# A change to a kernel

A Trainium2 kernel in Tile for eight cores. Each change is traced through the code before it is run; then its result is given, and at the end why.

## The inputs

From the reference program:

~~~python
D_MODEL = 1024
BATCH = 1
SEQ = 512
DEPTH = 2
GRID_W = 64
CTX_LEN = 256
N_MIXERS = 3
EPS = 1e-6
POOL_WINDOWS = (2, 4, 8, 16)
POOL_GROUPS = 4
POOL_GW = D_MODEL // POOL_GROUPS
HEAD_DIM = 128
N_HEADS = D_MODEL // HEAD_DIM
N_KV_HEADS = N_HEADS // 2
QKV_WIDTH = (N_HEADS + 2 * N_KV_HEADS) * HEAD_DIM
ROPE_BASE = 10000.0
Q_BLOCK = 128
CHUNK = 128
GMLP_HALF = 2 * D_MODEL
GMLP_GROUPS = 8
GMLP_GW = GMLP_HALF // GMLP_GROUPS
D_FF = 4 * D_MODEL
kernel_name = "hybrid_pool_gqa_gmlp_dit_block"
_drawn_inputs = setup_float32
def setup_float32(seed: int = 0) -> dict:
    key = jax.random.key(0)
    ks = jax.random.split(key, 24)
    f32 = jnp.float32
    D = D_MODEL
    nP, nA, nG = n_layers_of(0), n_layers_of(1), n_layers_of(2)
    def nrm(k, shape, s):
        return jax.random.normal(k, shape, f32) * s
    return {
        "x": nrm(ks[0], (BATCH, SEQ, D), 1.0),
        "c": nrm(ks[1], (BATCH, D), 1.0),
        "ctx": nrm(ks[2], (BATCH, CTX_LEN, D), 1.0),
        "c_ctx": nrm(ks[3], (D,), 1.0),
        "ada_w": nrm(ks[4], (DEPTH, D, 6 * D), 0.5 * D ** -0.5),
        "ada_b": nrm(ks[5], (DEPTH, 6 * D), 0.02),
        "norm_g": 1.0 + nrm(ks[6], (DEPTH, 2, D), 0.02),
        "mlp_w1": nrm(ks[7], (DEPTH, D, D_FF), D ** -0.5),
        "mlp_w2": nrm(ks[8], (DEPTH, D_FF, D), D_FF ** -0.5),
        "pool_w": nrm(ks[9], (nP, POOL_GROUPS, POOL_GW, POOL_GW), POOL_GW ** -0.5),
        "pool_scale": 1.0 + nrm(ks[10], (nP, D), 0.02),
        "attn_w_qkv": nrm(ks[11], (nA, D, QKV_WIDTH), D ** -0.5),
        "attn_w_o": nrm(ks[12], (nA, N_HEADS * HEAD_DIM, D), (N_HEADS * HEAD_DIM) ** -0.5),
        "attn_q_g": 1.0 + nrm(ks[13], (nA, HEAD_DIM), 0.02),
        "attn_k_g": 1.0 + nrm(ks[14], (nA, HEAD_DIM), 0.02),
        "gm_w_in": nrm(ks[15], (nG, D, 2 * GMLP_HALF), D ** -0.5),
        "gm_ln_g": 1.0 + nrm(ks[16], (nG, GMLP_HALF), 0.02),
        "gm_ln_b": nrm(ks[17], (nG, GMLP_HALF), 0.02),
        "gm_ws": nrm(ks[18], (nG, GMLP_GROUPS, CHUNK, CHUNK), CHUNK ** -0.5),
        "gm_bs": nrm(ks[19], (nG, GMLP_GROUPS, CHUNK), 0.02),
        "gm_w_out": nrm(ks[20], (nG, GMLP_HALF, D), GMLP_HALF ** -0.5),
        "final_g": 1.0 + nrm(ks[21], (D,), 0.02),
    }
def setup_float32(seed=0):
    import zlib
    import numpy as np
    out = dict(_drawn_inputs(seed))
    spreads = {}
    factors = {'ctx': 5.938,
     'norm_g': 4.136,
     'pool_scale': 8.0,
     'attn_q_g': 26.809,
     'attn_k_g': 28.134,
     'final_g': 7.471}
    for name, (base, spread) in spreads.items():
        noise = np.random.default_rng([zlib.crc32(name.encode()), seed]).standard_normal(out[name].shape)
        drawn = base * np.exp(spread * noise) if base else spread * noise
        out[name] = __import__('jax').numpy.asarray(drawn.astype(out[name].dtype))
    for name, factor in factors.items():
        out[name] = (out[name] * factor).astype(out[name].dtype)
    return out
def setup_inputs():
    return {k: jnp.asarray(v).astype(jnp.bfloat16) for k, v in setup_float32(0).items()}
~~~

## The kernel

This version passes the check below.

~~~python
import numpy as np
import concourse.bass as bass
from concourse import mybir
from concourse.expressions import smax, smin
from concourse.masks import make_identity
F32 = mybir.dt.float32
BF16 = mybir.dt.bfloat16
F16 = mybir.dt.float16
ALU = mybir.AluOpType
ACT = mybir.ActivationFunctionType
AX = mybir.AxisListType
EPS = 1e-6
SEMS = 30
WINDOWS = (2, 4, 8, 16)
def input_shard_spec():
    X = ("core_a", "core_b", "hbm")
    return {
        "ada_w": (None, None, X),
        "ada_b": (None, X),
        "mlp_w1": (None, None, X),
        "mlp_w2": (None, X, None),
        "attn_w_o": (None, X, None),
    }
def pool_table():
    tab = np.zeros((8, 128, 5, 96), np.float32)
    for core in range(8):
        for length, own, halo, row0, col0 in ((512, 64, 80, 0, 0), (256, 32, 48, 80, 64)):
            start = min(max(own * core - 8, 0), length - halo)
            for i in range(own):
                pos = own * core + i
                for g, win in enumerate(WINDOWS):
                    lo, hi = max(pos - win // 2, 0), min(pos + win - win // 2, length)
                    tab[core, row0 + lo - start : row0 + hi - start, g, col0 + i] = 1.0 / (hi - lo)
                    tab[core, row0 + pos - start, g, col0 + i] -= 1.0
                tab[core, row0 + pos - start, 4, col0 + i] = 1.0
    return tab.astype(np.float16).reshape(8 * 128, 5 * 96)
def rope_table():
    pos = np.arange(512).reshape(8, 2, 32).transpose(1, 0, 2).reshape(-1)
    inv = 10000.0 ** (-np.arange(0, 64, 2, dtype=np.float64) / 64)
    ang_r, ang_c = inv[:, None] * (pos // 64)[None], inv[:, None] * (pos % 64)[None]
    cos = np.concatenate([np.cos(ang_r)] * 2 + [np.cos(ang_c)] * 2)
    sin = np.concatenate([np.sin(ang_r)] * 2 + [np.sin(ang_c)] * 2)
    rot = np.zeros((128, 128))
    for base in (0, 64):
        for i in range(32):
            rot[base + 32 + i, base + i] = -1.0
            rot[base + i, base + 32 + i] = 1.0
    return np.concatenate([cos, sin, rot], 1).astype(np.float16)
def kernel(tc, ins, outs):
    nc = tc.nc
    out = outs[0]
    ptab_d = nc.inline_tensor(pool_table(), name="pool_table")
    rtab_d = nc.inline_tensor(rope_table(), name="rope_table")
    with (
        tc.sbuf_pool(name="const", bufs=1) as cp,
        tc.sbuf_pool(name="work", bufs=1) as wp,
        tc.sbuf_pool(name="rot", bufs=2) as rp,
        tc.psum_pool(name="ps", bufs=4) as pp,
        tc.psum_pool(name="ps2", bufs=2) as pp2,
    ):
        VAR = (0, 0, 1)
        def psum(name):
            return pp.tile([128, 512], F32, name=name, tag="one")
        def psum2(name):
            return pp2.tile([128, 2, 512], F32, name=name, tag="two")
        def kt(ps, n):
            return ps[:, 0 : 8 * n].rearrange("p (k t) -> p k t", k=8)
        def const(shape, dt, name, tag=None):
            return cp.tile(shape, dt, name=name, **({"tag": tag} if tag else {}))
        mods = [const([128, 48, 2], F32, f"mods{l}") for l in range(2)]
        m_all = [const([128, 8, 8, 16], F16, f"m0_all{s}") for s in range(2)]
        m_all += [const([128, 8, 8, 32], F16, f"m0_all{s}") for s in (2, 3)]
        m1_all = [const([128, 8, 8, 16], F16, f"m1_all{t}") for t in range(4)]
        a_all = [const([128, 8, 8, 32], F16, f"a_all{s}") for s in range(3)]
        rcv = [const([128, 8, 256], BF16, f"rcv{s}") for s in range(3)]
        rcvo = [const([128, 8, 128], BF16, f"rcvo{t}") for t in range(4)]
        rcv1 = [const([128, 8, 128], BF16, f"rcv1{t}") for t in range(3)]
        rcv1 += [const([128, 8, 64], BF16, f"rcv13{h}") for h in range(2)]
        fin = const([112, 8, 1024], BF16, "fin")
        finv = [fin[32 * t : 32 * t + 16] for t in range(4)]
        shared = [t[:] for t in (*mods, *m_all, *m1_all, *a_all, *rcv, *rcvo, *rcv1)] + finv
        adaw = [const([128, 8, 768], BF16, f"adaw{l}", f"aw{l}") for l in range(2)]
        w1 = [const([128, 8, 512], BF16, "w1_0", "wa")]
        w2 = [const([128, 4, 1024], BF16, "w2_0", "wb")]
        wo = const([128, 1024], BF16, "wo")
        rtab = const([128, 1152], F16, "rtab")
        poolw = const([128, 4, 2, 256], BF16, "poolw")
        idb = const([128, 128], BF16, "idb")
        idh = const([128, 128], F16, "idh")
        ones = const([128, 128], BF16, "ones")
        ones_h = const([128, 128], BF16, "ones_h")
        epst = const([128, 1], F32, "epst")
        S1 = const([16, 128], BF16, "S1")
        S2 = const([52, 128], BF16, "S2")
        S3 = const([10, 128], BF16, "S3")
        xt = const([128, 1024], BF16, "xt")
        ptab = const([128, 5, 96], F16, "ptab")
        def rsqrt_eps(dst, src):
            nc.scalar.activation(dst, src, ACT.Ln, bias=epst[:])
            nc.scalar.activation(dst, dst, ACT.Exp, scale=-0.5)
        with (
            tc.collective(replica_groups=[list(range(8))], shared_outs=shared, sems=SEMS) as cc,
            tc.manual_schedule(),
        ):
            sems = list(cc.sems)
            def bcast(dst, src, **kw):
                sem = sems.pop(0)
                inc = cc.remote_dma_broadcast_einops(dst, src, remote_sem=sem, **kw)
                return lambda full: cc.wait_inc(sem, inc, acquire=[full])
            def gather(dst, src):
                bcast(dst[:].rearrange("p r k t -> p r (k t)"), src[:].rearrange("p k t -> p (k t)"),
                      repeat="R p f -> S p R f")(dst[:])
            def scatter(dst, src):
                bcast(dst[:], src[:].rearrange("p s d t -> p s (d t)"), rearrange="R p S f -> S p R f")(dst[:])
            def gate(t):
                nc.gpsimd.memset(t, 0.0)
            vecsrc = lambda ap: ap.rearrange("(a b) -> a b", b=128)
            adasrc = [ins["ada_w"][l, :, :].rearrange("(k p) n -> p k n", p=128) for l in range(2)]
            nc.scalar.dma_start(out=S1[0:8, :], in_=vecsrc(ins["c"][0, :]))
            nc.scalar.dma_start(out=S1[8:16, :], in_=vecsrc(ins["c_ctx"][:]))
            nc.scalar.preload_act_table_set("natural_log_exp_and_others")
            for kk in range(3):
                nc.sync.dma_start(out=adaw[0][:, 2 * kk : 2 * kk + 2, :], in_=adasrc[0][:, 2 * kk : 2 * kk + 2, :])
            nc.scalar.dma_start(out=S2[0:12, :], in_=ins["ada_b"][:, :].rearrange("l (a b) -> (l a) b", b=128))
            nc.vector.memset(epst[:], EPS)
            nc.vector.memset(ones[:], 1.0 / 1024)
            nc.vector.memset(ones_h[:], 1.0 / 128)
            make_identity(nc, idb[:])
            nc.vector.tensor_copy(idh[:], idb[:])
            pid = nc.gpsimd.partition_id()
            s_lat = smin(smax(pid * 64 - 8, 0), 432)
            s_ctx = smin(smax(pid * 32 - 8, 0), 208)
            nc.gpsimd.dma_start(out=xt[0:80, :], in_=ins["x"][0, bass.ds(s_lat, 80), :])
            nc.gpsimd.dma_start(out=xt[80:128, :], in_=ins["ctx"][0, bass.ds(s_ctx, 48), :])
            nc.gpsimd.dma_start(out=adaw[0][:, 6:8, :], in_=adasrc[0][:, 6:8, :])
            nc.gpsimd.dma_start(out=ptab[:].rearrange("p a b -> p (a b)"), in_=ptab_d[bass.ds(pid * 128, 128), :])
            nc.gpsimd.dma_start(out=poolw[:], in_=ins["pool_w"][0, :, :, :].rearrange("g (k p) d -> p g k d", p=128))
            pc = pp.tile([128, 16], BF16, name="pc", tag="one")
            nc.tensor.transpose(pc[:], S1[:], idb[0:16, 0:16])
            cv = const([128, 16], F32, "cv")
            nc.vector.tensor_copy(cv[:], pc[:])
            ex = wp.tile([128, 16], F32, name="ex")
            nc.scalar.activation(ex[:], cv[:], ACT.Exp, scale=-1.0)
            nc.scalar.dma_start(out=S2[12:44, :], in_=ins["norm_g"][:, :, :].rearrange("l i (a b) -> (l i a) b", b=128))
            nc.scalar.dma_start(out=S2[44:52, :], in_=vecsrc(ins["pool_scale"][0, :]))
            nc.vector.tensor_scalar(ex[:], ex[:], 1.0, None, ALU.add)
            nc.vector.reciprocal(ex[:], ex[:])
            sil = wp.tile([128, 16], F32, name="sil")
            nc.vector.tensor_tensor(sil[:], cv[:], ex[:], ALU.mult)
            s4 = const([128, 8, 4], BF16, "s4")
            silv = sil[:].rearrange("p (v k) -> p k v", v=2)
            nc.vector.tensor_copy(s4[:, :, 0:2], silv)
            nc.vector.tensor_tensor(s4[:, :, 2:4], silv, s4[:, :, 0:2], ALU.subtract)
            def ada_mm(l, ps, pieces):
                for q in pieces:
                    for j in range(6):
                        for k in (2 * q, 2 * q + 1):
                            nc.tensor.matmul(
                                ps[:, 24 * q + 4 * j : 24 * q + 4 * j + 4],
                                adaw[l][:, k, 128 * j : 128 * j + 128], s4[:, k, :],
                                start=k == 2 * q, stop=k == 2 * q + 1,
                            )
            def ada_out(l, ps):
                tmp = wp.tile([128, 6, 2], F32, name=f"mt{l}")
                nc.vector.tensor_reduce(
                    tmp[:], ps[:, 0:96].rearrange("p (q j h v) -> p j v q h", q=4, j=6, h=2), AX.XY, ALU.add
                )
                md = const([128, 6, 2], F32, f"md{l}")
                nc.vector.tensor_tensor(
                    md[:], tmp[:], vec[:, 6 * l : 6 * l + 6].unsqueeze(2).broadcast_to((128, 6, 2)), ALU.add
                )
                bcast(
                    mods[l][:].rearrange("p (r j) v -> p r (j v)", r=8), md[:].rearrange("p j v -> p (j v)"),
                    repeat="R p f -> S p R f",
                )(mods[l][:])
            pa0 = psum("pa0")
            ada_mm(0, pa0, (0, 1, 2))
            scr = wp.tile([128, 1024], BF16, name="scr")
            ssx = wp.tile([128, 1], F32, name="ssx")
            nc.scalar.activation(scr[:], xt[:], ACT.Square, scale=1.0 / 32, accum_out=ssx[:])
            rx = wp.tile([128, 1], F32, name="rx")
            rsqrt_eps(rx[:], ssx[:])
            vec = const([128, 52], F32, "vec")
            normg = lambda l, i: vec[:, 12 + 16 * l + 8 * i : 20 + 16 * l + 8 * i]
            psc = vec[:, 44:52]
            vec3 = const([128, 10], F32, "vec3")
            qg, kg, fg = vec3[:, 0:1], vec3[:, 1:2], vec3[:, 2:10]
            pv = pp.tile([128, 52], BF16, name="pv", tag="one")
            nc.tensor.transpose(pv[:], S2[:], idb[0:52, 0:52])
            nc.vector.tensor_copy(vec[:], pv[:])
            ada_mm(0, pa0, (3,))
            ada_out(0, pa0)
            gate(w1[0][0:1, 0, 0:1])
            nc.sync.dma_start(out=w1[0][:], in_=ins["mlp_w1"][0, :, :].rearrange("(k p) n -> p k n", p=128))
            xn = wp.tile([128, 1024], F16, name="xn")
            nc.vector.tensor_scalar(xn[:], xt[:], rx[:], None, ALU.mult)
            pxT = psum2("pxT")
            for k in range(8):
                nc.tensor.matmul(
                    pxT[:, k // 4, 96 * (k % 4) : 96 * (k % 4) + 96],
                    xt[:, 128 * k : 128 * k + 128], ptab[:, 4, :], start=True, stop=True,
                )
            xT = const([128, 8, 96], F32, "xT")
            nc.scalar.activation(
                xT[:].rearrange("p (a b) t -> p a b t", a=2),
                pxT[:, :, 0:384].rearrange("p a (b t) -> p a b t", t=96), ACT.Copy,
            )
            ppT = psum2("ppT")
            for k in range(8):
                nc.tensor.matmul(
                    ppT[:, k // 4, 96 * (k % 4) : 96 * (k % 4) + 96],
                    xn[:, 128 * k : 128 * k + 128], ptab[:, k // 2, :], start=True, stop=True,
                )
            def warm(n, w=512):
                ps = psum("warm")
                for _ in range(n):
                    nc.tensor.matmul(ps[:, 0:w], idb[:], xn[:, 0:w], start=True, stop=True)
            warm(3, 256)
            def chunk(l, q):
                return mods[l][:, 8 * q : 8 * q + 8, :]
            def gscale(l, i, q, name):
                t = const([128, 8, 2], F32, name)
                nc.vector.scalar_tensor_tensor(
                    t[:], chunk(l, q), 1.0, normg(l, i).unsqueeze(2).broadcast_to((128, 8, 2)), ALU.add, ALU.mult
                )
                return t
            def ch(sc, var, n):
                return sc[:, :, var : var + 1].broadcast_to((128, 8, n))
            def vmul(dst, a, b):
                nc.vector.tensor_tensor(dst, a, b, ALU.mult)
            def vadd(dst, a, b):
                nc.vector.tensor_tensor(dst, a, b, ALU.add)
            class Chain:
                def __init__(self, n, var, name, G, h_prev, A, B, dst, h=None):
                    self.n, self.var, self.name, self.G, self.h_prev = n, var, name, G, h_prev
                    self.A, self.B, self.dst = A, B, dst
                    self.h = h if h is not None else const([128, 8, n], F32, f"h{name}")[:]
                def residual(self, ps):
                    n = self.n
                    vmul(self.h, kt(ps, n), ch(self.G, self.var, n))
                    vadd(self.h, self.h, self.h_prev)
                    self.sq = rp.tile([128, 8, n], BF16, name="sq", tag=f"sq{n}")
                    nc.scalar.activation(self.sq[:], self.h, ACT.Square)
                    self.u = rp.tile([128, 8, n], F32, name="u", tag=f"u{n}")
                    vmul(self.u[:], self.h, ch(self.A, self.var, n))
                def stat(self):
                    n = self.n
                    ps = psum(f"ss{self.name}")
                    for k in range(8):
                        nc.tensor.matmul(ps[:, 0:n], ones[:], self.sq[:, k, :], start=k == 0, stop=k == 7)
                    self.rs = rp.tile([128, n], F32, name="rs", tag=f"rs{n}")
                    rsqrt_eps(self.rs[:], ps[:, 0:n])
                def finish(self):
                    n = self.n
                    m = rp.tile([128, 8, n], F16, name="m", tag=f"m{n}")
                    vmul(self.u[:], self.u[:], self.rs[:].unsqueeze(1).broadcast_to((128, 8, n)))
                    vadd(m[:], self.u[:], ch(self.B, self.var, n))
                    gather(self.dst, m)
            def reduce_pe(buf, name, n):
                ps = psum(f"red{name}")
                for r in range(8):
                    nc.tensor.matmul(ps[:, 0 : 8 * n], idb[:], buf[:, r, :], start=r == 0, stop=r == 7)
                return ps
            A0 = gscale(0, 0, 1, "A0")
            Gp = const([128, 8, 2], F32, "Gp")
            ppv = ppT[:, :, 0:384].rearrange("p a (b t) -> p a b t", t=96)
            pT = [None] * 4
            py = [None] * 4
            PART = ((0, 16, 0), (16, 32, 0), (32, 64, 0), (64, 96, 1))
            def pool_scale(s):
                lo, hi, var = PART[s]
                pT[s] = wp.tile([128, 8, hi - lo], F16, name=f"pT{s}")
                vmul(
                    pT[s][:].rearrange("p (a b) t -> p a b t", a=2), ppv[:, :, :, lo:hi],
                    A0[:, :, var : var + 1].rearrange("p (a b) t -> p a b t", a=2).broadcast_to((128, 2, 4, hi - lo)),
                )
            def pool_mm(s):
                n = PART[s][1] - PART[s][0]
                py[s] = psum(f"py{s}")
                for dt in range(8):
                    for k in range(2):
                        nc.tensor.matmul(
                            py[s][:, n * dt : n * dt + n],
                            poolw[:, dt // 2, k, 128 * (dt % 2) : 128 * (dt % 2) + 128],
                            pT[s][:, 2 * (dt // 2) + k, :], start=k == 0, stop=k == 1,
                        )
            pool_scale(0)
            pool_mm(0)
            pool_scale(1)
            pool_mm(1)
            vmul(Gp[:], chunk(0, 2), psc.unsqueeze(2).broadcast_to((128, 8, 2)))
            A1 = gscale(0, 1, 4, "A1")
            h1 = [const([128, 8, 32], F32, f"h0{s}") for s in range(3)]
            h1p = [h1[0][:, :, 0:16], h1[0][:, :, 16:32], h1[1][:], h1[2][:]]
            c0 = [
                Chain(hi - lo, var, f"0{s}", Gp, xT[:, :, lo:hi], A1, chunk(0, 3), m_all[s], h1p[s])
                for s, (lo, hi, var) in enumerate(PART)
            ]
            warm(3, 256)
            c0[0].residual(py[0])
            c0[0].stat()
            warm(2)
            pool_scale(2)
            c0[1].residual(py[1])
            c0[0].finish()
            c0[1].stat()
            c0[1].finish()
            for lo, hi in ((0, 512), (512, 1024)):
                gate(w2[0][0:1, 0, lo : lo + 1])
                nc.sync.dma_start(
                    out=w2[0][:, :, lo:hi], in_=ins["mlp_w2"][0, :, lo:hi].rearrange("(k p) n -> p k n", p=128)
                )
            def ada1_load(lo, hi):
                gate(adaw[1][0:1, lo, 0:1])
                nc.sync.dma_start(out=adaw[1][:, lo:hi, :], in_=adasrc[1][:, lo:hi, :])
            ada1_load(0, 4)
            pool_mm(2)
            warm(2)
            pa1 = psum2("pa1")
            pa1v = pa1[:, 0, :]
            c0[2].residual(py[2])
            def start2():
                c0[2].stat()
                pool_scale(3)
                c0[2].finish()
            def start3():
                c0[3].stat()
                c0[3].finish()
                ada1_load(4, 8)
            wqkv = const([128, 8, 3, 128], BF16, "wqkv", "aw0")
            def late_loads():
                kv = pid // 2
                wsrc = ins["attn_w_qkv"][0, :, :].rearrange("(k p) n -> p k n", p=128)
                nc.gpsimd.dma_start(out=wqkv[:, :, 0, :], in_=wsrc[:, :, bass.ds(pid * 128, 128)])
                nc.gpsimd.dma_start(out=wqkv[:, :, 1, :], in_=wsrc[:, :, bass.ds(kv * 128 + 1024, 128)])
                nc.gpsimd.dma_start(out=wqkv[:, :, 2, :], in_=wsrc[:, :, bass.ds(kv * 128 + 1536, 128)])
                gate(rtab[0:1, 0:1])
                nc.sync.dma_start(out=rtab[:], in_=rtab_d[:, :])
                nc.sync.dma_start(out=S3[0:1, :], in_=ins["attn_q_g"][:, :])
                nc.sync.dma_start(out=S3[1:2, :], in_=ins["attn_k_g"][:, :])
                nc.sync.dma_start(out=S3[2:10, :], in_=vecsrc(ins["final_g"][:]))
            def p1_half(u, z, hook):
                for g in range(2):
                    ps = psum("pz")
                    for i in range(2):
                        f = 2 * g + i
                        for k in range(8):
                            nc.tensor.matmul(
                                ps[:, 128 * i : 128 * i + 128].rearrange("p (r t) -> p r t", r=8),
                                w1[0][:, k, 128 * f : 128 * f + 128], m_all[u][:, :, k, :],
                                start=k == 0, stop=k == 7,
                            )
                    r = rp.tile([128, 256], F32, name="relu", tag="t2")
                    nc.scalar.activation(r[:], ps[:, 0:256], ACT.Relu)
                    for i in range(2):
                        rv = r[:, 128 * i : 128 * i + 128].rearrange("p (r t) -> p r t", r=8)
                        vmul(
                            z[:, 2 * g + i].rearrange("p (r t) -> p r t", r=8)[:, :, 16 * u : 16 * u + 16], rv, rv
                        )
                    if g == 0:
                        hook()
            def mlp0(s, hooks):
                z = rp.tile([128, 4, 256], BF16, name="z", tag="z")
                if s == 0:
                    p1_half(0, z, start2)
                    pool_mm(3)
                    c0[3].residual(py[3])
                    p1_half(1, z, lambda: None)
                    start3()
                for f in range(4 if s else 0):
                    ps = psum("pz")
                    pvw = ps[:, 0:256].rearrange("p (r t) -> p r t", r=8)
                    for k in range(8):
                        nc.tensor.matmul(
                            pvw, w1[0][:, k, 128 * f : 128 * f + 128], m_all[s + 1][:, :, k, :],
                            start=k == 0, stop=k == 7,
                        )
                    r = rp.tile([128, 256], F32, name="relu", tag="t2")
                    nc.scalar.activation(r[:], ps[:, 0:256], ACT.Relu)
                    vmul(z[:, f], r[:], r[:])
                    hooks.get(("f", f), lambda: None)()
                part = rp.tile([128, 8, 8, 32], BF16, name="part", tag="part")
                for dt in range(8):
                    ps = psum("po")
                    for f in range(4):
                        nc.tensor.matmul(
                            ps[:, 0:256], w2[0][:, f, 128 * dt : 128 * dt + 128], z[:, f],
                            start=f == 0, stop=f == 3,
                        )
                    copy_to(part[:, :, dt, :], ps, dt)
                    hooks.get(("d", dt), lambda: None)()
                scatter(rcv[s], part)
            def copy_to(dst, ps, i):
                src = ps[:, 0:256].rearrange("p (r t) -> p r t", r=8)
                if i % 2:
                    nc.vector.tensor_copy(dst, src)
                else:
                    nc.scalar.activation(dst, src, ACT.Copy)
            c1 = [None] * 3
            AB = {}
            def ada1_tail():
                ada_mm(1, pa1v, (0, 1, 2, 3))
                ada_out(1, pa1v)
            def ada1_scales():
                AB[2] = gscale(1, 0, 1, "A2")
                AB[3] = gscale(1, 1, 4, "A3")
                for s in range(3):
                    c1[s] = Chain(32, VAR[s], f"1{s}", chunk(0, 5), h1[s][:], AB[2], chunk(1, 0), a_all[s])
            rotm, cosm = [], []
            fdiag = const([128, 8, 128], BF16, "fdiag")
            def fdiags(lo, hi):
                for k in range(lo, hi):
                    nc.vector.tensor_scalar(fdiag[:, k, :], idb[:], fg[:, k : k + 1], None, ALU.mult)
            def rope_consts():
                pg = pp.tile([128, 10], BF16, name="pg", tag="one")
                nc.tensor.transpose(pg[:], S3[:], idb[0:10, 0:10])
                nc.vector.tensor_copy(vec3[:], pg[:])
                for i, g in enumerate((qg, kg)):
                    gs = const([128, 1], F32, f"gs{i}")
                    nc.vector.tensor_scalar(gs[:], g, 128.0 ** -0.5 if i == 0 else 1.0, None, ALU.mult)
                    rm = const([128, 128], F16, f"rm{i}")
                    nc.vector.tensor_scalar(rm[:], rtab[:, 1024:1152], gs[:], None, ALU.mult)
                    cm = const([128, 512], F16, f"cm{i}")
                    nc.vector.tensor_scalar(cm[:], rtab[:, 0:512], gs[:], None, ALU.mult)
                    rotm.append(rm)
                    cosm.append(cm)
            def load1():
                gate(wo[0:1, 0:1])
                nc.sync.dma_start(out=wo[:], in_=ins["attn_w_o"][0, :, :])
            mlp0(0, {})
            mlp0(1, {
                ("f", 1): lambda: (ada1_tail(), late_loads()),
                ("f", 2): ada1_scales,
                ("f", 3): lambda: c1[0].residual(reduce_pe(rcv[0], "00", 32)),
                ("d", 2): lambda: c1[0].stat(),
                ("d", 3): lambda: c1[0].finish(),
            })
            load1()
            mlp0(2, {
                ("f", 2): rope_consts,
                ("f", 3): lambda: c1[1].residual(reduce_pe(rcv[1], "01", 32)),
                ("d", 2): lambda: c1[1].stat(),
                ("d", 3): lambda: c1[1].finish(),
                ("d", 4): lambda: fdiags(0, 4),
                ("d", 5): lambda: fdiags(4, 8),
            })
            w1.append(const([128, 8, 512], BF16, "w1_1", "wa"))
            w2.append(const([128, 4, 1024], BF16, "w2_1", "wb"))
            gate(w1[1][0:1, 0, 0:1])
            nc.sync.dma_start(out=w1[1][:], in_=ins["mlp_w1"][1, :, :].rearrange("(k p) n -> p k n", p=128))
            qT = [const([128, 256], F16, f"qT{s}") for s in range(2)]
            kT = const([128, 768], F16, "kT")
            V = const([128, 6, 128], BF16, "V")
            def project(ps, s, c):
                for k in range(8):
                    nc.tensor.matmul(
                        ps[:, 0:256].rearrange("p (r t) -> p r t", r=8), wqkv[:, k, c, :], a_all[s][:, :, k, :],
                        start=k == 0, stop=k == 7,
                    )
            def square(ps):
                sq = rp.tile([128, 256], BF16, name="hsq", tag="hsq")
                nc.scalar.activation(sq[:], ps[:, 0:256], ACT.Square)
                return sq
            def head_stat(sq):
                ss = psum("hs")
                nc.tensor.matmul(ss[:, 0:256], ones_h[:], sq[:], start=True, stop=True)
                rs = rp.tile([128, 256], F32, name="hrs", tag="hrs")
                rsqrt_eps(rs[:], ss[:, 0:256])
                return rs
            def normed(ps, rs):
                xh = rp.tile([128, 256], F16, name="xh", tag="xh")
                vmul(xh[:], ps[:, 0:256], rs[:])
                return xh
            def rope_mm(i, s, xh):
                pr = psum("pr")
                nc.tensor.matmul(pr[:, 0:256], rotm[i][:], xh[:], start=True, stop=True)
                t1 = rp.tile([128, 256], F32, name="t1", tag="t1")
                nc.gpsimd.tensor_mul(t1[:], xh[:], cosm[i][:, 256 * s : 256 * s + 256])
                return pr, t1
            def rope_add(i, s, prt, dst):
                pr, t1 = prt
                t2 = rp.tile([128, 256], F32, name="t2", tag="t2")
                vmul(t2[:], pr[:, 0:256], rtab[:, 512 + 256 * s : 768 + 256 * s])
                three = lambda t: t.rearrange("p (r u t) -> p r u t", r=8, u=2)
                if i:
                    vadd(dst, t1[:], t2[:])
                else:
                    vadd(dst.rearrange("p (u r t) -> p r u t", r=8, u=2), three(t1[:]), three(t2[:]))
            def rope(i, s, xh, dst):
                rope_add(i, s, rope_mm(i, s, xh), dst)
            def v_copy(ps):
                vT = rp.tile([128, 256], BF16, name="vT", tag="vT")
                nc.scalar.activation(vT[:], ps[:, 0:256], ACT.Copy)
                return vT
            def v_trans(s, vT):
                pt = pp.tile([128, 2, 128], BF16, name="ptv", tag="one")
                for i in range(2):
                    nc.tensor.transpose(pt[:, i, :], vT[:, 128 * i : 128 * i + 128], idb[:])
                nc.scalar.activation(V[:, 2 * s : 2 * s + 2, :], pt[:], ACT.Copy)
            pj = [psum2(f"pj{s}") for s in range(2)]
            pk = [pj[s][:, 0, :] for s in range(2)]
            pq = [pj[s][:, 1, :] for s in range(2)]
            pvs = [None] * 3
            def project_v(s):
                pvs[s] = psum(f"pvs{s}")
                project(pvs[s], s, 2)
                return v_copy(pvs[s])
            kd = lambda s: kT[:, 256 * s : 256 * s + 256]
            project(pk[0], 0, 1)
            project(pq[0], 0, 0)
            sqk = square(pk[0])
            sqq = square(pq[0])
            vT0 = project_v(0)
            rk = head_stat(sqk)
            xk = normed(pk[0], rk)
            rq = head_stat(sqq)
            c1[2].residual(reduce_pe(rcv[2], "02", 32))
            project(pk[1], 1, 1)
            krot = rope_mm(1, 0, xk)
            v_trans(0, vT0)
            c1[2].stat()
            rope_add(1, 0, krot, kd(0))
            xq0 = normed(pq[0], rq)
            project(pq[1], 1, 0)
            c1[2].finish()
            gate(w2[1][0:1, 0, 0:1])
            nc.sync.dma_start(out=w2[1][:], in_=ins["mlp_w2"][1, :, :].rearrange("(k p) n -> p k n", p=128))
            sqk = square(pk[1])
            sqq = square(pq[1])
            vT1 = project_v(1)
            rk = head_stat(sqk)
            xk = normed(pk[1], rk)
            qrot = rope_mm(0, 0, xq0)
            rq = head_stat(sqq)
            rope_add(0, 0, qrot, qT[0][:])
            rope(1, 1, xk, kd(1))
            xq = normed(pq[1], rq)
            v_trans(1, vT1)
            def scores(t, sc, parts):
                for lo, hi in parts:
                    nc.tensor.matmul(
                        sc[:, lo:hi], qT[t // 2][:, 128 * (t % 2) : 128 * (t % 2) + 128], kT[:, lo:hi],
                        start=True, stop=True,
                    )
            def sctile():
                return psum2("sc")[:].rearrange("p a b -> p (a b)")
            def rowmax(dst, src):
                nc.vector.tensor_reduce(dst, src, AX.X, ALU.max, negate=True)
            sc = [None] * 4
            pkc = psum("pkc")
            project(pkc, 2, 1)
            sqk = square(pkc)
            for t in range(2):
                sc[t] = sctile()
                scores(t, sc[t], ((0, 512),))
            nm2c = rp.tile([128, 2], F32, name="nm2c", tag="nm2c")
            rowmax(nm2c[:, 0:1], sc[0][:, 0:512])
            rk = head_stat(sqk)
            nc.vector.scalar_tensor_tensor(kd(2), pkc[:, 0:256], kg, rk[:], ALU.mult, ALU.mult)
            vT2 = project_v(2)
            v_trans(2, vT2)
            def late_max(t, parts):
                scores(t, sc[t], parts)
                return negmax(t)
            def negmax(t):
                nm = rp.tile([128, 1], F32, name="nm", tag="nm")
                rowmax(nm[:], sc[t][:, 0:768])
                return nm[:]
            def late_scores(t):
                sc[t] = sctile()
                scores(t, sc[t], ((0, 512), (512, 768)))
            def exps(t, nm):
                p = rp.tile([128, 768], F16, name="p")
                sm = rp.tile([128, 1], F32, name="sm")
                nc.scalar.activation(p[:], sc[t][:, 0:768], ACT.Exp, bias=nm, accum_out=sm[:])
                return p, sm
            def diag(sm):
                rsm = rp.tile([128, 1], F32, name="rsm")
                nc.vector.reciprocal(rsm[:], sm[:])
                D = rp.tile([128, 128], F16, name="D")
                nc.vector.tensor_scalar(D[:], idh[:], rsm[:], None, ALU.mult)
                return D
            def trans(p, D, act=False):
                pTs = rp.tile([128, 6, 128], BF16, name="pTs")
                for half in range(2):
                    pt = psum("ptr")
                    for i in range(3):
                        kk = 3 * half + i
                        nc.tensor.matmul(
                            pt[:, 128 * i : 128 * i + 128], p[:, 128 * kk : 128 * kk + 128], D[:],
                            start=True, stop=True,
                        )
                    dst = pTs[:, 3 * half : 3 * half + 3].rearrange("p a b -> p (a b)")
                    if half and not act:
                        nc.vector.tensor_copy(dst, pt[:, 0:384])
                    else:
                        nc.scalar.activation(dst, pt[:, 0:384], ACT.Copy)
                return pTs
            def attend(t, pTs):
                po = psum("poT")
                for kk in range(6):
                    nc.tensor.matmul(po[:, 0:128], V[:, kk], pTs[:, kk], start=kk == 0, stop=kk == 5)
                oT = rp.tile([128, 128], BF16, name="oT", tag="oT")
                nc.scalar.activation(oT[:], po[:, 0:128], ACT.Copy)
                return oT
            def copy_half(dst, ps, eng):
                n = dst.shape[2]
                src = ps.rearrange("p (d r t) -> p r d t", d=n, r=8)
                if eng:
                    nc.vector.tensor_copy(dst, src)
                else:
                    nc.scalar.activation(dst, src, ACT.Copy)
            def out_proj(t, oT):
                part = rp.tile([128, 8, 8, 16], BF16, name="parto", tag="parto")
                for half in range(2):
                    ps = psum("pw")
                    for i in range(4):
                        dt = 4 * half + i
                        nc.tensor.matmul(
                            ps[:, 128 * i : 128 * i + 128], wo[:, 128 * dt : 128 * dt + 128], oT[:],
                            start=True, stop=True,
                        )
                    copy_half(part[:, :, 4 * half : 4 * half + 4, :], ps[:], half)
                scatter(rcvo[t], part)
            def phase1(t, hooks):
                z = rp.tile([128, 4, 128], BF16, name="z1", tag="z1")
                for g in range(2):
                    ps = psum("pz1")
                    for i in range(2):
                        f = 2 * g + i
                        pvw = ps[:, 128 * i : 128 * i + 128].rearrange("p (r t) -> p r t", r=8)
                        for k in range(8):
                            nc.tensor.matmul(
                                pvw, w1[1][:, k, 128 * f : 128 * f + 128], m1_all[t][:, :, k, :],
                                start=k == 0, stop=k == 7,
                            )
                    r = rp.tile([128, 256], F32, name="relu", tag="t2")
                    nc.scalar.activation(r[:], ps[:, 0:256], ACT.Relu)
                    vmul(z[:, 2 * g : 2 * g + 2].rearrange("p a b -> p (a b)"), r[:], r[:])
                    for fn in hooks[g]:
                        fn()
                return z
            def phase2(t, z, hooks=((), ())):
                if t < 3:
                    part = rp.tile([128, 8, 8, 16], BF16, name="parto", tag="parto")
                for half in range(2):
                    ps = psum("po1")
                    for i in range(4):
                        dt = 4 * half + i
                        for f in range(4):
                            nc.tensor.matmul(
                                ps[:, 128 * i : 128 * i + 128], w2[1][:, f, 128 * dt : 128 * dt + 128], z[:, f],
                                start=f == 0, stop=f == 3,
                            )
                    if t < 3:
                        copy_half(part[:, :, 4 * half : 4 * half + 4, :], ps[:], half)
                    else:
                        ph = rp.tile([128, 8, 4, 16], BF16, name="parth", tag="parth")
                        copy_half(ph[:, :, 0:2, :], ps[:, 0:256], 0)
                        copy_half(ph[:, :, 2:4, :], ps[:, 256:512], 1)
                        scatter(rcv1[3 + half], ph)
                    if t < 3 and half:
                        scatter(rcv1[t], part)
                    for fn in hooks[half]:
                        fn()
            class Last:
                def __init__(self, t):
                    self.t = t
                def reduce(self):
                    self.red = reduce_pe(rcv1[self.t], f"1{self.t}", 16)
                def half(self, h):
                    if h == 0:
                        self.h = rp.tile([128, 8, 16], BF16, name="h4b", tag="h4b")
                        self.sq = rp.tile([128, 8, 16], BF16, name="sq", tag="sq16")
                        self.pot = []
                    red = psum2("red13")[:, 0, 0:64]
                    for r in range(8):
                        nc.tensor.matmul(red, idb[:], rcv1[3 + h][:, r, :], start=r == 0, stop=r == 7)
                    sl = slice(4 * h, 4 * h + 4)
                    hf = rp.tile([128, 4, 16], F32, name="h4h", tag="h4h")
                    vmul(
                        hf[:], red.rearrange("p (k t) -> p k t", k=4),
                        chunk(1, 5)[:, sl, 0:1].broadcast_to((128, 4, 16)),
                    )
                    vadd(self.h[:, sl, :], hf[:], c2[3].h[:, sl, :])
                    nc.scalar.activation(self.sq[:, sl, :], self.h[:, sl, :], ACT.Square)
                    if h == 0:
                        self.turn(0)
                def turn(self, i):
                    self.pot.append(psum(f"pot{i}"))
                    for k in range(4):
                        nc.tensor.matmul(
                            self.pot[i][0:16, 128 * k : 128 * k + 128],
                            self.h[:, 4 * i + k, :], fdiag[:, 4 * i + k, :], start=True, stop=True,
                        )
                def residual(self):
                    hf = rp.tile([128, 8, 16], F32, name="h4", tag="h4")
                    vmul(hf[:], kt(self.red, 16), ch(chunk(1, 5), 0, 16))
                    self.h = rp.tile([128, 8, 16], BF16, name="h4b", tag="h4b")
                    vadd(self.h[:], hf[:], c2[self.t].h)
                    self.sq = rp.tile([128, 8, 16], BF16, name="sq", tag="sq16")
                    nc.scalar.activation(self.sq[:], self.h[:], ACT.Square)
                def stat(self):
                    ps = psum2("ssf")[0:16, 0, :]
                    if self.t < 3:
                        self.pot = []
                        self.turn(0)
                    for k in range(8):
                        nc.tensor.matmul(ps[:, 0:1], self.sq[:, k, :], ones[:, 0:1], start=k == 0, stop=k == 7)
                    self.turn(1)
                    rs = rp.tile([16, 1], F32, name="rsf", tag="rsf")
                    nc.scalar.activation(rs[:], ps[:, 0:1], ACT.Ln, bias=epst[0:16])
                    nc.scalar.activation(rs[:], rs[:], ACT.Exp, scale=-0.5)
                    self.rs = rs
                def store(self):
                    t = self.t
                    ot = ots[32 * t : 32 * t + 16]
                    nc.vector.tensor_scalar(ot[:, 0:512], self.pot[0][0:16, :], self.rs[:], None, ALU.mult)
                    nc.scalar.activation(ot[:, 512:1024], self.pot[1][0:16, :], ACT.Copy, scale=self.rs[:])
                    dst = out[0, :, :].rearrange("(r s p) f -> s p r f", s=4, p=16)[t]
                    if t < 3:
                        bcast(finv[t], ot, repeat="R p f -> S p R f")(finv[t])
                        nc.sync.dma_start(out=dst, in_=finv[t])
                    else:
                        for lo, eng in ((0, nc.sync), (512, nc.scalar)):
                            part = finv[3][:, :, lo : lo + 512]
                            bcast(part, ot[:, lo : lo + 512], repeat="R p f -> S p R f")(part)
                            eng.dma_start(out=dst[:, :, lo : lo + 512], in_=part)
            ots = const([112, 1024], BF16, "ots")
            c2 = [
                Chain(
                    16, 0, f"2{t}", chunk(1, 2), c1[t // 2].h[:, :, 16 * (t % 2) : 16 * (t % 2) + 16],
                    AB[3], chunk(1, 3), m1_all[t],
                )
                for t in range(4)
            ]
            last = [Last(t) for t in range(4)]
            red = lambda t: c2[t].residual(reduce_pe(rcvo[t], f"o{t}", 16))
            p = [None] * 4
            D = [None] * 4
            scores(0, sc[0], ((512, 768),))
            rowmax(nm2c[:, 1:2], sc[0][:, 512:768])
            nm0t = rp.tile([128, 1], F32, name="nm", tag="nm")
            nc.vector.tensor_tensor(nm0t[:], nm2c[:, 0:1], nm2c[:, 1:2], ALU.min)
            nm0 = nm0t[:]
            nm1 = late_max(1, ((512, 768),))
            prt = rope_mm(0, 1, xq)
            warm(8)
            p[0] = exps(0, nm0)
            D[0] = diag(p[0][1])
            p[1] = exps(1, nm1)
            D[1] = diag(p[1][1])
            pt0 = trans(p[0][0], D[0])
            rope_add(0, 1, prt, qT[1][:])
            o0 = attend(0, pt0)
            pt1 = trans(p[1][0], D[1])
            out_proj(0, o0)
            late_scores(2)
            nm2 = negmax(2)
            o1 = attend(1, pt1)
            out_proj(1, o1)
            late_scores(3)
            p[2] = exps(2, nm2)
            red(0)
            warm(5, 256)
            D[2] = diag(p[2][1])
            c2[0].stat()
            c2[0].finish()
            pt2 = trans(p[2][0], D[2], act=True)
            red(1)
            o2 = attend(2, pt2)
            nm3 = negmax(3)
            p[3] = exps(3, nm3)
            D[3] = diag(p[3][1])
            late = {}
            def tile2():
                out_proj(2, o2)
                c2[1].stat()
                c2[1].finish()
            def tile3():
                late["p3"] = trans(p[3][0], D[3])
            z0 = phase1(0, ([tile2], [tile3]))
            def tile3b():
                o3 = attend(3, late["p3"])
                red(2)
                out_proj(3, o3)
            phase2(0, z0, ([tile3b], [c2[2].stat, c2[2].finish]))
            z1 = phase1(1, ([], []))
            red(3)
            z2 = phase1(2, ([c2[3].stat, c2[3].finish], [last[0].reduce, last[0].residual]))
            phase2(1, z1, ([], [last[0].stat, last[0].store]))
            z3 = phase1(3, ([], []))
            phase2(2, z2, ([last[1].reduce, last[1].residual], [last[1].stat, last[1].store]))
            phase2(3, z3, ([last[2].reduce, last[2].residual], [last[2].stat]))
            last[3].half(0)
            last[2].store()
            last[3].half(1)
            last[3].stat()
            last[3].store()
~~~

## The check

Each version is built for the chip and then run in the instruction-level simulator with its race detector on. The run must end, and the outputs must be finite and agree with the reference within bounds. A version can fail by a data race, a semaphore race, a deadlock, NaN or inf, wrong values, a read of memory that it has not written, or a refusal by the build. The simulator fills memory that was never written with NaN and refuses most reads of bytes that still belong to an earlier tile. Tile gives a tile its slot at its first write; tiles of one tag take their slots in the order in which the code first writes them, while other ready work may be reordered; a deadlock over slots is found when the kernel is built. The race detector takes semaphore waits and drains, with what follows from them, as order. Queue order serves between TensorE's matmuls and transposes, except in the row-tile case below; on another engine it does not order a compute instruction's write after an earlier compute instruction's read, whatever the distance. It also counts as data races, when nothing orders them, two engines on one PSUM bank and 32-partition quadrant, reads included; two matmuls from different row tiles of one tiling mode into one bank and quadrant; and two Pool instructions in which different Q7 cores both read or both write the same 16 partitions, the cores being counted from each operand's start partition. A wait on an engine's compute instruction covers its earlier compute instructions. Most reads of SBUF or PSUM bytes last written under another tensor's name are refused, padding included.

## Change 1, to the kernel above

~~~diff
--- before.py
+++ after.py
@@ -672,7 +672,7 @@
                     if h == 0:
                         self.h = rp.tile([128, 8, 16], BF16, name="h4b", tag="h4b")
                         self.sq = rp.tile([128, 8, 16], BF16, name="sq", tag="sq16")
-                        self.pot = []
+                        self.ssp, self.pot2 = psum2("ssf")[:, 0, :], psum("pot")
                     red = psum2("red13")[:, 0, 0:64]
                     for r in range(8):
                         nc.tensor.matmul(red, idb[:], rcv1[3 + h][:, r, :], start=r == 0, stop=r == 7)
@@ -684,8 +684,30 @@
                     )
                     vadd(self.h[:, sl, :], hf[:], c2[3].h[:, sl, :])
                     nc.scalar.activation(self.sq[:, sl, :], self.h[:, sl, :], ACT.Square)
-                    if h == 0:
-                        self.turn(0)
+                    q = 32 * h
+                    for k in range(4 * h, 4 * h + 4):
+                        nc.tensor.matmul(
+                            self.pot2[q : q + 16, 128 * (k % 4) : 128 * (k % 4) + 128], self.h[:, k, :],
+                            fdiag[:, k, :], start=True, stop=True, tile_position=(0, q),
+                        )
+                    for k in range(4 * h, 4 * h + 4):
+                        for q in (0, 32):
+                            nc.tensor.matmul(
+                                self.ssp[q : q + 16, 0:1], self.sq[:, k, :], ones[:, 0:1],
+                                start=k == 0, stop=k == 7, tile_position=(0, q),
+                            )
+                def finish(self):
+                    rs = rp.tile([48, 1], F32, name="rsg", tag="rsg")
+                    nc.scalar.activation(rs[:], self.ssp[0:48, 0:1], ACT.Ln, bias=epst[0:48])
+                    nc.scalar.activation(rs[:], rs[:], ACT.Exp, scale=-0.5)
+                    ot = ots[0:48, 0:512]
+                    nc.vector.tensor_scalar(ot[:, 0:256], self.pot2[0:48, 0:256], rs[:], None, ALU.mult)
+                    nc.scalar.activation(ot[:, 256:512], self.pot2[0:48, 256:512], ACT.Copy, scale=rs[:])
+                    dst = out[0, :, :].rearrange("(r s p) f -> s p r f", s=4, p=16)[3]
+                    for q, eng in ((0, nc.sync), (32, nc.scalar)):
+                        part = finv[3][:, :, 16 * q : 16 * q + 512]
+                        bcast(part, ot[q : q + 16], repeat="R p f -> S p R f")(part)
+                        eng.dma_start(out=dst[:, :, 16 * q : 16 * q + 512], in_=part)
                 def turn(self, i):
                     self.pot.append(psum(f"pot{i}"))
                     for k in range(4):
@@ -702,9 +724,8 @@
                     nc.scalar.activation(self.sq[:], self.h[:], ACT.Square)
                 def stat(self):
                     ps = psum2("ssf")[0:16, 0, :]
-                    if self.t < 3:
-                        self.pot = []
-                        self.turn(0)
+                    self.pot = []
+                    self.turn(0)
                     for k in range(8):
                         nc.tensor.matmul(ps[:, 0:1], self.sq[:, k, :], ones[:, 0:1], start=k == 0, stop=k == 7)
                     self.turn(1)
@@ -718,15 +739,9 @@
                     nc.vector.tensor_scalar(ot[:, 0:512], self.pot[0][0:16, :], self.rs[:], None, ALU.mult)
                     nc.scalar.activation(ot[:, 512:1024], self.pot[1][0:16, :], ACT.Copy, scale=self.rs[:])
                     dst = out[0, :, :].rearrange("(r s p) f -> s p r f", s=4, p=16)[t]
-                    if t < 3:
-                        bcast(finv[t], ot, repeat="R p f -> S p R f")(finv[t])
-                        nc.sync.dma_start(out=dst, in_=finv[t])
-                    else:
-                        for lo, eng in ((0, nc.sync), (512, nc.scalar)):
-                            part = finv[3][:, :, lo : lo + 512]
-                            bcast(part, ot[:, lo : lo + 512], repeat="R p f -> S p R f")(part)
-                            eng.dma_start(out=dst[:, :, lo : lo + 512], in_=part)
-            ots = const([112, 1024], BF16, "ots")
+                    bcast(finv[t], ot, repeat="R p f -> S p R f")(finv[t])
+                    nc.sync.dma_start(out=dst, in_=finv[t])
+            ots = const([80, 1024], BF16, "ots")
             c2 = [
                 Chain(
                     16, 0, f"2{t}", chunk(1, 2), c1[t // 2].h[:, :, 16 * (t % 2) : 16 * (t % 2) + 16],
@@ -792,8 +807,7 @@
             z3 = phase1(3, ([], []))
             phase2(2, z2, ([last[1].reduce, last[1].residual], [last[1].stat, last[1].store]))
             phase2(3, z3, ([last[2].reduce, last[2].residual], [last[2].stat]))
+            last[2].store()
             last[3].half(0)
-            last[2].store()
             last[3].half(1)
-            last[3].stat()
-            last[3].store()
+            last[3].finish()
~~~

### Trace

**1. The diff, hunk by hunk.**
- `half`, top: `self.pot = []` becomes `self.ssp, self.pot2 = psum2("ssf")[:, 0, :], psum("pot")`. This adds one tile of tag "two" and one of tag "one".
- `half`, tail: `turn(0)` becomes four matmuls into `pot2[q : q + 16, ...]` with `q = 32 * h`, and eight into `ssp` at rows 0 and 32.
- New `finish`: Ln/Exp on `ssp[0:48, 0:1]`, two scalings of `pot2[0:48]` into `ots[0:48, 0:512]`, two broadcasts and two stores. New tag "rsg", [48, 1].
- `stat` always does `self.pot = []` and `turn(0)`.
- `store` keeps only the branch for `t < 3`.
- `ots` goes from 112 rows to 80.
- Tail: `last[2].store()` moves ahead of `last[3].half(0)`, and `finish()` replaces `stat()` and `store()`.

**2. Which element goes where?**
For h = 0, k = 0..3 gives q = 0 and columns 0, 128, 256, 384 of `pot2` rows 0-15. For h = 1, k = 4..7 gives q = 32 and columns `128 * (k % 4)`, again 0..384, of rows 32-47. Output features 0-511 therefore sit in rows 0-15 and features 512-1023 in rows 32-47. In `finish`, q = 0 sends `ot[0:16]` to `finv[3][:, :, 0:512]`, and q = 32 sends `ot[32:48]` to columns 16·32 = 512 up to 1024. The mapping is right.

**3. Does the reuse of the name `q` break the loops?**
`q = 32 * h` is read in the first loop, and only afterwards does `for q in (0, 32)` rebind it. The next call of `half` sets it again. Nothing is lost.

**4. Is the accumulation in `ssp` sound?**
For k = 0 both positions start; k = 1..3 follow in `half(0)`, k = 4..7 in `half(1)`, with stop at k = 7. The group for rows 0-15 is in quadrant 0 and the other in quadrant 1 of one bank. By the Trainium skill's PSUM page, the clear made by a starting matmul covers the bank times only the quadrants it writes, so the start at row 32 leaves quadrant 0 alone. The matmuls into `pot2` all use `start=True` and do not accumulate. `red13` is a different tile. The sums are right in rows 0-15 and 32-47.

**5. Are the matmuls legal at `tile_position=(0, q)`?**
Operands start at SBUF partition 0 with 128 rows, and the output starts at PSUM row 0 or 32. The TensorE page asks that the row come from the operands' start and the column from the output's start, and both agree. The row tile is 0 throughout, so no two different row tiles meet in one bank. What the builder infers as tile size is not printed.

**6. Can the slots deadlock?**
Tag "two" has 2 slots. First writes run: `ssf` of `last[2]`, then `red13` of h = 0, then the new `ssf`, then `red13` of h = 1. The `ssf` of `last[2]` is freed after its Ln, and `red13` of h = 0 after the `vmul` into `hf`, which needs nothing later. The new `ssf` stays until `finish`, leaving one slot for the second `red13`. Tag "one" has 4 slots; the two `pot` tiles of `last[2]` are read by its `store`, now earlier than `half(0)`, and `pot2` takes one more. No tile waits on a later one.

**7. Semaphores.**
The last row tile made two broadcasts before and makes two now, each popping one entry, so the total stays the same. `last[2].store` issues its single broadcast earlier on every core alike. No wait was removed with the old branch except those re-created in `finish`.

**8. Do the writes into `ots[0:48, 0:512]` overtake earlier reads?**
Rows 0-15 were the source of tile 0's broadcast, and rows 32-47 of tile 1's. They are now written again under the same tile `ots`. Those broadcasts read through the tile's own access pattern, so the access history has a read to order the write after, and Tile generates that wait. `last[2]` uses rows 64-79, which fit in 80 and do not overlap. Row offsets of the DMA source (32) and destination (96) differ, which a DMA may do.

**9. Engines in `finish`.**
VectorE reads columns 0-255 of `pot2` and ScalarE columns 256-511, in one bank and the same quadrants. The language's bank tracker serialises such pairs, so no bank conflict arises from it. The input starts at partition 0, as do `rs` and `ot`, and SBUF output is bf16, which is allowed.

**10. Who wrote every row that `finish` reads?**
The read is `self.ssp[0:48, 0:1]`, that is, 48 partitions. The writers are `self.ssp[q : q + 16, 0:1]` with q = 0 and 32, so rows 0-15 and 32-47. Each stationary operand `self.sq[:, k, :]` is [128, 16], so a matmul yields 16 rows and no more. Rows 16-31 have no writer under this `ssf` tile. Could a matmul of 16 columns fill its whole quadrant? The PSUM page says that on the inactive partitions of a written quadrant the written bit is set and the data is untouched. No `memset` of `ssp` or `pot2` appears in the diff.

**11. What do rows 16-31 hold?**
The two slots of tag "two" have carried `pxT`, `pj0`, `pj1` and the `sc` tiles, whose matmuls write all 128 rows of column 0 in bank 0. Later holders such as the `ssf` tiles of `last[0..2]` write rows 0-15 only. So partition 16, column 0 was last written under another tensor's name. The Ln over `ssp[0:48, 0:1]` is a read of such bytes.

**12. The same question for `pot2`.**
`self.pot2[0:48, 0:256]` and `[0:48, 256:512]` also span rows 16-31, written by neither q = 0 nor q = 32. Earlier "one" tiles such as `po1` filled 128 rows of 512 columns. These are two further reads of the same kind. That `ot[16:32]` is never sent out does not help, because the read itself is what the check refuses, padding included.

**13. Weighing.**
The address mapping, accumulation, slots and semaphores close. The finding is the 48-row span across a 16-row gap. The Ln in `finish` is met first, after all its matmuls, and holds on every schedule and core, since no instruction writes those rows under the new name. The forecast is a refused read of another tile's data at that Ln; a builder refusal over the tile position is the lesser possibility.

Verdict before the run: it reads memory that it has not written, or goes out of bounds (chance of passing: 4 in 100).

### Result

The version read memory that it had not written, or went out of bounds.

~~~text
concourse.bass_interp.WorkerFailure: Worker process crashed during simulation: 1 (exit code 1), 2 (exit code 1), 3 (exit code 1), 4 (exit code 1), 6 (exit code 1), 7 (exit code 1), 8 (exit code 1)
Worker 1 raised RuntimeError: Attempt to read data for psum tensor ssf_1974 (id: 142) accessed memory that's potentially conflicting with
- sc_1269 (line 65, id: 90)
(The other workers' errors are in this exception's `raised`, and on stderr.)
~~~

## Trying a fix

Steps 10 and 11 found it: `ssf_1974` (id 142) is `self.ssp`, and `sc_1269` (id 90, line 65) last wrote the gap rows that the Ln reads. Step 12's reads of `pot2` have the same gap. Both tiles need writes there; quadrant-aligned memsets keep the merged 48-row operations.

~~~diff
--- before.py
+++ after.py
@@ -674,4 +674,6 @@
                         self.sq = rp.tile([128, 8, 16], BF16, name="sq", tag="sq16")
                         self.ssp, self.pot2 = psum2("ssf")[:, 0, :], psum("pot")
+                        nc.vector.memset(self.ssp[0:32, 0:1], 0.0)
+                        nc.vector.memset(self.pot2[0:32, :], 0.0)
                     red = psum2("red13")[:, 0, 0:64]
                     for r in range(8):
~~~

The memsets write rows 0-31 and the matmuls then overwrite rows 0-15 and fill 32-47, so all 48 rows belong to the new tiles; EPS keeps the gap's Ln finite. The new `ssf` now takes its slot before `red13`, but its two predecessors in the tag can be released. The remaining risk is a fault in the broadcasts from rows 0 and 32 into partition 96, or in the rewriting of `ots`, which the first error hid. Chance of passing: 84 in 100.

The patched version passed the check.

The pass confirms that the gap rows of `ssp` needed a writer under the new tile's name; the forecast held, though nothing was run on a chip. The patch meets the check's rule and keeps the 48-row operations. It changes no row that is sent out: in rows 16-31 it only gives the padding a writer, so it quiets the check and leaves the output as it would be. The matmuls into rows 0-15 now wait for VectorE memsets whose values they overwrite. The memset of `pot2` was not tested alone.

## Why change 1 failed

The deciding rule is the check's own: most reads of bytes last written under another tensor's name, this Ln's among them, are refused, padding included. Before the change, `stat` and `store` read only the 16 rows `[0:16]` that the matmuls of the last tile had written, so no gap was ever read.

A chip would likely not be harmed (not run): the Trainium skill's VectorE page makes each partition an independent lane (for ScalarE, which runs the Ln, this is inferred) and its PSUM page leaves inactive partitions' data untouched, and only `ot[q : q + 16]` is sent, so the stale rows 16-31 reach no output.

The trace in hindsight. The forecast was right. Step 10 decided it: 16 stationary columns give 16 rows, against a read of 48. Step 11 named the `sc` tiles among the earlier holders of the slot, and the message confirms one.

Step 12's further reads of `pot2[0:48, ...]` come after the failing Ln, so no run shows them as a fault. The patched version writes those rows as well and no longer has that gap. Its pass settles for the simulator the doubts of steps 5 and 7 to 9: `tile_position=(0, q)`, semaphores, the engines in `finish` and the reuse of `ots`. Step 6's order, which the memsets changed, was settled by the failed version: a deadlock over slots is found when the kernel is built, and that version was built and reached the simulator. The failure lists seven workers without 5, so step 13's claim for every core rests on the code being common to all.

To carry over. When row groups of a PSUM tile are packed at 32-partition offsets and then read by one instruction across the span, count the rows each matmul writes from its stationary columns and check that the gaps have a writer under that tile's name.
